# A change to a kernel

A Trainium2 kernel in Tile. Each change is traced through the code before it is run; then its result is given, and at the end why.

## The inputs

From the reference program:

~~~python
D_MODEL = 1024
BATCH = 1
SEQ = 512
DEPTH = 1
CHUNK = 64
BAND_CHUNKS = 9
ATTN_HEADS = 8
HEAD_DIM = 64
ATTN_WIDTH = ATTN_HEADS * HEAD_DIM
POOL_WINDOWS = (2, 4, 8, 16)
POOL_GROUPS = len(POOL_WINDOWS)
POOL_WIDTH = D_MODEL // 2
POOL_GROUP_DIM = POOL_WIDTH // POOL_GROUPS
MAX_REL_DIST = 256
N_REL = 2 * MAX_REL_DIST + 1
D_FF = 2816
CONV_WIDTH = 3
N_BRANCH = 2
IN_WIDTH = 3 * ATTN_WIDTH + POOL_WIDTH + N_BRANCH * D_MODEL
EPS = 1e-6
D_MIX = D_MODEL
D_PLE = 256
DA = D_MIX // 2
HA = 4
DA_V = DA // HA
DA_QK = DA_V // 2
DB = D_MIX - DA
HB = 16
DB_H = DB // HB
D_IN = 3 * DA + 3 * DB
GRID_W = 64
WIN_R = 8
WIN_C = 16
Q_COLS = 16
K_COLS = 32
ROPE_THETA = 10000.0
Q_BLOCK = 128
NEG = -1e30
N_GROUPS = 4
EXPERTS_PER_GROUP = 8
N_EXPERTS = N_GROUPS * EXPERTS_PER_GROUP
TOP_K = 2
D_EXPERT = 512
MOE_BLOCK = 128
_drawn_inputs = setup_inputs
def setup_inputs(seed=0):
    out = dict(first_inputs(seed))
    for name, value in second_inputs(seed + 1).items():
        if name != "x":
            out[name + "_2"] = value
    return out
def setup_inputs(seed=0):
    import zlib
    import numpy as np
    out = dict(_drawn_inputs(seed))
    spreads = {}
    factors = {'b_gate': 7.363,
     'rel_bias': 3.162,
     'conv_b': 3.314,
     'g_mix_2': 3.873,
     'g_qa_2': 4.955,
     'g_ka_2': 4.646,
     'lam_q1_2': 3.019,
     'g_sub_2': 5.012,
     'g_qb_2': 8.0,
     'g_kb_2': 8.0,
     'rpb_2': 5.716,
     'g_ffn_2': 3.219,
     'g_plg_2': 32.985,
     'g_ple_2': 35.725}
    for name, (base, spread) in spreads.items():
        noise = np.random.default_rng([zlib.crc32(name.encode()), seed]).standard_normal(out[name].shape)
        drawn = base * np.exp(spread * noise) if base else spread * noise
        out[name] = __import__('jax').numpy.asarray(drawn.astype(out[name].dtype))
    for name, factor in factors.items():
        out[name] = (out[name] * factor).astype(out[name].dtype)
    return out
~~~

## The kernel

This version passes the check below. Parts that the changes do not touch are left out, as marked.

~~~python
import math
from collections import deque
from contextlib import ExitStack
import numpy as np
import concourse.bacc as bacc
import concourse.bass as bass
import concourse.tile as tile
from concourse import bass_utils, mybir
F32 = mybir.dt.float32
F32R = mybir.dt.float32r
AF = mybir.ActivationFunctionType
OP = mybir.AluOpType
AX = mybir.AxisListType
PSUM = bass.MemoryType.PSUM
P = 128
S = 512
D = 1024
KC = D // P
D_FF = 2816
NF = D_FF // P
NEG = -1e30
EPS = 1e-6
LAM_INIT = 0.8 - 0.6 * math.exp(-0.3 * 0)
N_EXP = 32
SLOTS = 64
RING_A, RING_B, ONCE = 8, 4, 4
# ... lines 27 to 35 stand in the diff
def _tiles(w, order):
    k, n = w.shape
    t = w.reshape(k // P, P, n // P, P)
    ks = np.array([a for a, _ in order])
    ms = np.array([b for _, b in order])
    t = t[ks, :, ms, :]
    t = t.reshape(-1, 8, P, P).transpose(0, 2, 1, 3)
    return np.ascontiguousarray(t.reshape(-1, P, 8 * P))
def _m_major(k, ms):
    return [(kk, m) for m in ms for kk in range(k)]
def _k_major(k, ms):
    return [(kk, m) for kk in range(k) for m in ms]
_COLS = {}
def _col_layout():
    at = 0
# ... lines 51 to 59 left out
def _cst_layout():
    at = 0
    for name, n in (
        ("ident", 128), ("tri", 128), ("iota64", 64), ("invc", 64), ("b64", 8),
# ... lines 64 to 69 left out
def _constants():
    f = np.float32
    c = {}
    c["ident"] = np.eye(P, dtype=f)
# ... lines 74 to 88 left out
def _na_index():
    r, cl, kr, kc = np.meshgrid(np.arange(8), np.arange(16), np.arange(8), np.arange(32), indexing="ij")
    res = []
    for j in (0, 1, 3):
        c = 16 * j + cl
        cs = np.clip(c - 8, 0, 48)
# ... lines 95 to 102 left out
def _layout(inputs):
# ... lines 104 to 108 left out
    pT = a["p_2"][0, 0].T
    L["pT"] = np.ascontiguousarray(pT.reshape(2, P, S).transpose(1, 0, 2))
    def cols(v):
        return v.reshape(-1, P).T
# ... lines 113 to 115 left out
    parts = {
# ... lines 117 to 120 left out
        "gsub": cols(a["g_sub_2"][0]), "gqb": cols(np.tile(a["g_qb_2"][0], 4)), "gkb": cols(np.tile(a["g_kb_2"][0], 4)),
# ... lines 122 to 138 left out
    ao, po = a["w_attn_out"][0], a["w_pool_out"][0]
# ... lines 140 to 142 left out
    at = []
# ... lines 144 to 146 left out
    at = []
# ... lines 148 to 160 left out
def _r(ap):
    return ap.bitcast(F32)
# ... lines 163 to 171 left out
def _drain(gen):
    for _ in gen:
        pass
class Prog:
    def __init__(self, tc, A, ctx, stop=None):
        self.tc, self.nc, self.A, self.ctx, self.stop = tc, tc.nc, A, ctx, stop
        nc = self.nc
        self.cp = ctx.enter_context(tc.tile_pool(name="cp", bufs=1))
        self.base = ExitStack()
        self.ring = self.base.enter_context(tc.tile_pool(name="ring", bufs=4))
        self.hls = [self.base.enter_context(tc.tile_pool(name="hl", bufs=2))]
        self.nk = self.base.enter_context(tc.tile_pool(name="nk", bufs=2))
# ... lines 184 to 197 left out
        self.ident = self.cst("ident")
        self.ones = self.cp.tile([P, P], F32, name="ones")
# ... lines 200 to 207 left out
    def psum(self, mm, at):
        if self.psx is not None:
            self.psx.close()
        self.psx = ExitStack()
        self.n_mm = mm
        self.pd = self.psx.enter_context(self.tc.tile_pool(name=f"pd{mm}", bufs=mm, space=PSUM))
        self.pa = self.psx.enter_context(self.tc.tile_pool(name=f"pa{mm}", bufs=at, space=PSUM))
    def name(self, s):
        self.n += 1
        return f"{s}_{self.n}"
    def ps(self, tag="mm", shape=(P, S)):
        pool = self.pd if tag == "mm" else self.pa
        return pool.tile(list(shape), F32, tag=tag, name=self.name(tag))
    def stream(self, name, fine=0):
        ap = self.A[name]
        raws, halves = {}, {}
        def load(i):
            if i not in raws:
                raws[i] = self.ring.tile([P, 1024], F32, tag="raw", name=self.name("raw"))
                for s in (slice(0, 512), slice(512, 1024)) if i < fine else (slice(0, 1024),):
                    self.nc.sync.dma_start(raws[i][:, s], ap[i][:, s])
            return raws[i]
        def half(i, pin=False):
            if i not in halves:
                halves[i] = self.split_w(load(i), i < fine, pin)
            return halves[i]
# ... lines 234 to 240 left out
        tile_of.load = load
        tile_of.half = half
        return tile_of
    def split_w(self, raw, fine=False, pin=False):
        hl = self.hls[self.nhl // 2 % len(self.hls)]
        self.nhl += 1
        hi = hl.tile([P, 8, P], F32R, tag="wh", name=self.name("wh"))
        lo = hl.tile([P, 8, P], F32R, tag="wl", name=self.name("wl"))
        h2, l2 = hi.rearrange("p a b -> p (a b)"), lo.rearrange("p a b -> p (a b)")
        for s in (slice(0, 512), slice(512, 1024)) if fine else (slice(0, 1024),):
            i = self.nc.scalar.copy(h2[:, s], raw[:, s])
            j = self.nc.vector.tensor_sub(l2[:, s], raw[:, s], _r(h2)[:, s])
            if pin:
# ... lines 254 to 259 stand in the diff
        mm(out, w[0], x[1], start=False, stop=False)
        mm(out, w[1], x[0], start=False, stop=last)
    def dense(self, w, x, jobs, group=1, hooks=None, spare=0):
        jobs, tags = list(jobs), ["mm"] * min(group, self.n_mm) + ["at"] * (max(group - self.n_mm, 0) + spare)
        while jobs:
            now, jobs = jobs[:group], jobs[group:]
            pss = [self.ps(tags.pop(0) if tags else "mm") for _ in now]
            for h, s in enumerate(HALVES if hooks else (FULL,)):
                for k in range(now[0][1]):
                    xk = [t[:, s] for t in x(k)]
                    for (t0, n, _), ps in zip(now, pss):
                        self.mm3(ps[:, s], w(t0 + k), xk, k == 0, k == n - 1)
                        yield 650.0
# ... lines 273 to 275 left out
            for (_, _, put), ps in zip(now, pss):
                put(ps)
    def dense_halves(self, w, x, jobs, hook):
        pss = [self.ps() for _ in jobs]
# ... lines 280 to 286 left out
    def dense_tok(self, w, x, t0, put):
        pv = [self.ps() for _ in range(3)] + [self.ps("at")]
        mm = self.nc.tensor.matmul
        for k in range(KC):
            wr = w.row(t0 + 4 * k, 4)
            for b in range(4):
                xh, xl = (t[:, b * P : (b + 1) * P] for t in x(k))
                mm(pv[b], xh, wr[0], start=k == 0, stop=False)
                mm(pv[b], xl, wr[0], start=False, stop=False)
                mm(pv[b], xh, wr[1], start=False, stop=k == KC - 1)
                yield 650.0
        for b in range(4):
            put(b, pv[b])
    def dense_pairs(self, w, x, t0, put, tags, hooks=(None, None)):
        mm = self.nc.tensor.matmul
        for h in range(2):
            pv = [self.ps(t) for t in tags[h]]
            for k in range(KC):
                wr = w.row(t0 + 4 * k, 4)
                for i, ps in enumerate(pv):
                    xh, xl = (t[:, (2 * h + i) * P : (2 * h + i + 1) * P] for t in x(k))
# ... lines 308 to 314 left out
    def split(self, src, hi, lo, scale=None):
# ... lines 316 to 322 left out
    def scaled(self, at, name, c, n=1):
# ... lines 324 to 326 left out
    def ssq(self, pool=None, acc=None):
        nc, pool = self.nc, pool or self.nk
        if acc is None:
            acc = pool.tile([P, S], F32, tag="sqacc", name=self.name("sqacc"), bufs=1)
        last = {}
        def add(chunk, c, s=FULL):
# ... lines 333 to 342 left out
            ps = self.ps("at")[:, : s.stop - s.start]
# ... lines 344 to 347 left out
    def ssq_cols(self, by_token):
        nc, sums, sqs = self.nc, {}, []
        def add(chunk, c, s):
            if c == 0:
                sums[s.start] = self.ps("at")
            n = s.stop - s.start
            if c % 2 == 0:
                sqs.append(self.nk.tile([P, S], F32, tag="sq", name=self.name("sq"), bufs=3))
# ... lines 356 to 366 left out
            ps = self.ps("at")
# ... lines 368 to 374 left out
    def rstd(self, out, ps, n, pool=None, exact=False, tmp=None, unit=1.0, pin=False, behind=False):
# ... lines 376 to 382 left out
        nc.scalar.activation(out, out, AF.Exp, scale=-0.5)
# ... lines 384 to 391 left out
    def bridge(self, h, src, g, resid, xh, xl, gname, add=None, between={}):
# ... lines 393 to 420 left out
        ps = self.ps("at")
# ... lines 422 to 424 left out
    def block1(self):
        tc, nc, A = self.tc, self.nc, self.A
        self.hlx, ctx, first = ExitStack(), ExitStack(), ExitStack()
        self.hls.append(self.hlx.enter_context(tc.tile_pool(name="hl2", bufs=2, side="right")))
        mid = first.enter_context(tc.tile_pool(name="mid1", bufs=4, side="right"))
        big = ctx.enter_context(tc.tile_pool(name="big1", bufs=3))
        wk = first.enter_context(tc.tile_pool(name="wk1", bufs=2))
# ... lines 432 to 435 left out
        def A_(tag, n, name):
            return wk.tile([P, n], F32, tag=tag, name=name, bufs=2)
        w = self.stream("w_in", 1)
        xh, xl = bigt("xh"), bigt("xl")
        xc = []
        warm = self.ps("at")
# ... lines 442 to 453 left out
        add, done = self.ssq()
# ... lines 455 to 468 left out
        _drain(self.dense(w, x, [(m * 8, KC, put_qk(m)) for m in range(8)], group=3))
        _drain(self.dense_tok(w, x, 64, lambda b, ps: nc.scalar.activation(v[:, b], ps, AF.Copy, scale=r1t[:, b : b + 1])))
# ... lines 471 to 488 left out
                sc = self.ps("at")
# ... lines 490 to 502 left out
        def attention():
            both, prs = [], {0: scores(0)}
            yield 4000.0
            for h in range(8):
# ... lines 507 to 509 left out
                pr, pTs = prs.pop(h), []
                for kb in range(4):
                    pt = self.ps("at")
# ... lines 513 to 515 left out
                    pT = A_(f"p{kb}", n, f"pT{h}_{kb}")
# ... lines 517 to 520 left out
                if h % 2:
                    po = self.ps("at")
# ... lines 523 to 530 left out
        hb = wk.tile([P, 16], F32, tag="hb", name="hb", bufs=1)
# ... lines 532 to 534 left out
        def put_u(g):
            def put(ps):
                W = POOL_W[g]
                up = wk.tile([P, 16 + S], F32, tag="up", name=f"up{g}")
# ... lines 539 to 541 left out
                while sh < W:
                    nxt = wk.tile([P, 16 + S], F32, tag="win", name=f"win{g}_{sh}")
# ... lines 544 to 559 left out
        def side():
# ... lines 561 to 565 left out
        _drain(fill)
        self.log_exp_set()
        ph, pl = midt("ph", F32R), midt("pl", F32R)
# ... lines 569 to 572 left out
            ps = self.ps("at")
# ... lines 574 to 586 left out
        for m in range(KC):
            for j, (hi, lo) in enumerate(((oh, ol), (ph, pl))):
                _drain(self.dense(w, lambda k: (hi[:, k], lo[:, k]), [(m * 8 + j * 4, 4, put_y(m, j))]))
# ... lines 590 to 593 left out
        add, done = self.ssq()
# ... lines 595 to 603 left out
        _drain(self.dense(w, y, jobs[:5], group=3))
# ... lines 605 to 611 left out
        self.xhl = lambda i: (xp.tile([P, KC, S], F32R, tag="xh", name=f"xh{i}"), xp.tile([P, KC, S], F32R, tag="xl", name=f"xl{i}"))
# ... lines 613 to 615 left out
    def ffn(self):
        tc, nc, A = self.tc, self.nc, self.A
        ctx = ExitStack()
        act = ctx.enter_context(tc.tile_pool(name="act2", bufs=12))
        wk = ctx.enter_context(tc.tile_pool(name="wk2", bufs=2))
        xh, xl = self.xhl(1)
        add, done = self.ssq_cols(False)
# ... lines 623 to 662 left out
        def put_f(half, m):
            def put(ps, s=FULL):
                if half == 0:
                    nc.scalar.copy(f[:, m], ps)
# ... lines 667 to 670 left out
        for half in range(2):
            jobs = [(m * 16 + j * 8, KC, put_up(m, j)) for m in range(half * 11, half * 11 + 11) for j in range(2)]
            for n, _ in enumerate(self.dense(wu, lambda k: (xh[:, k], xl[:, k]), jobs, group=3, hooks=None if half else hooks, spare=0 if half else 2)):
# ... lines 674 to 679 left out
            if not half:
                _drain(self.dense(wd, a, jobs, group=3))
        _drain(self.dense(wd, a, jobs[:6], group=3))
        self.gp = self.scaled(8, "nffnpost", -0.5 / D, 8)
        rp = self.rp = self.nk.tile([P, S], F32, tag="r", name="rfp")
        self.dense_halves(wd, a, jobs[6:], lambda: self.rstd(rp[:, HALVES[0]], donef(HALVES[0]), D))
        self.rstd(rp[:, HALVES[1]], donef(HALVES[1]), D)
        ctx.close()
    def ple(self, T, gp):
        nc = self.nc
        t = self.mp.tile([P, 4, D], F32, name="plew", tag="hnh")
        w, pT = t[:, 0:2].rearrange("p a (b c) -> p (a b) c", c=P), t[:, 2].rearrange("p (b s) -> p b s", s=S)
        nc.sync.dma_start(pT, self.A["pT"])
        for i in range(2):
            nc.sync.dma_start(t[:, i], self.A["w_ple"][i])
        yield
        self.pn = []
        sums = self.rple = T("rple", tag="xs", bufs=1, pool=gp)
        for m in range(KC):
            if m % 4 == 0:
# ... lines 700 to 706 stand in the diff
            else:
                sq = T(f"plq{m}")
                nc.scalar.activation(sq, ps, AF.Square)
# ... lines 710 to 716 stand in the diff
        tc, nc, A = self.tc, self.nc, self.A
        left, right, work, first = ExitStack(), ExitStack(), ExitStack(), ExitStack()
        pv = left.enter_context(tc.tile_pool(name="pv3", bufs=1))
        mid = left.enter_context(tc.tile_pool(name="mid3", bufs=2))
        op = work.enter_context(tc.tile_pool(name="op3", bufs=1))
        wk = work.enter_context(tc.tile_pool(name="wk3", bufs=2))
        xh, xl = self.xhl(2)
        add, done = self.ssq_cols(True)
        w = self.stream("w_in2")
        bridge = lambda h, between={}: self.bridge(h, self.f, self.gp, self.xT, xh, xl, "gmix", None, between)
        w.half(0)
        bridge(0, {0: lambda: w.half(1, True), 2: lambda: w.half(2, True)})
        oh, ol = ({1: op.tile([P, 4, S], F32R, name=n + "1")} for n in ("oh", "ol"))
        def midt(n, dt=F32):
            return mid.tile([P, 4, S], dt, tag="mid", name=n)
        def T(n, name, dt=F32):
            return hp[0].tile([P, n], dt, tag="t", name=name, bufs=5)
        def H(tag, name, bufs=2):
            return hp[0].tile([P, S], F32, tag=tag, name=name, bufs=bufs)
        def one(name, n=1, bufs=1):
            return wk.tile([P, n], F32, tag=name.split("_")[0], name=name, bufs=bufs)
        ropeg = wk.tile([P, 384], F32, tag="rope", name="rope", bufs=1)
# ... lines 739 to 742 left out
        c2 = -0.5 / D
        gqb = self.scaled(25, "gqb", 32.0 ** -0.5 * -0.5 / 32)
        gkb = self.scaled(26, "gkb", -0.5 / 32)
        turn = {}
        for i in range(2):
            g = ropeg[:, 256 + 64 * i : 320 + 64 * i]
            t = wk.tile([P, 2, 4, 64], F32, tag=f"turn{i}", name=f"turn{i}", bufs=1)
            for o in range(2):
                for f, c in ((0, 1.0), (1, 1.0 if o else -1.0)):
                    nc.vector.scalar_tensor_tensor(
                        t[:, f, :, 32 * o : 32 * o + 32], rope[:, f], c * (-0.5 if i else 0.5 * 64.0**-0.5) / 64,
                        g[:, 32 * (o ^ f) : 32 * (o ^ f) + 32].unsqueeze(1).to_broadcast([P, 4, 32]), OP.mult, OP.mult,
                    )
            turn[i] = t
        sums, r2t, ebs = one("sums", 4), one("r2t", 4), {n: one(f"eb{n}", 4) for n in (32, 64)}
# ... lines 758 to 763 left out
        def after0():
# ... lines 765 to 767 left out
            hp.append(first.enter_context(tc.tile_pool(name="hp3", bufs=2, side="right")))
# ... lines 769 to 773 left out
        waiting = deque()
        def heads(name, n, finish, tables=None):
            k = S // n
            v = lambda t: t.rearrange("p (h d) -> p h d", d=n)
            def put(h, pss):
# ... lines 779 to 791 left out
                for i, ps in enumerate(pss):
                    y = H("hy", f"y{name}{h}{i}", 3)
                    nc.vector.tensor_mul(v(y), v(ps), q[:, i * k : (i + 1) * k].unsqueeze(2).to_broadcast([P, k, n]))
                    if tables is not None:
                        cs, sn = (tables[:, f, 2 * h + i].unsqueeze(1).to_broadcast([P, k, n]) for f in range(2))
# ... lines 797 to 801 left out
                    waiting.append((finish, 2 * h + i, y))
            return put
        def turned(finish, b, y):
            pt = self.ps("at")
# ... lines 806 to 842 left out
        _drain(project([
# ... lines 844 to 856 left out
        def n_scores(c, j):
# ... lines 858 to 868 left out
            for hp in range(2):
                s = T(512, f"s{c}{j}{hp}")
                z = one(f"zb_{c}{j}{hp}", 2, 4)
                sc = self.ps("at")
                for e in range(2):
                    hh = hp * 2 + e
                    hs = slice(32 * hh, 32 * hh + 32)
                    cs = slice(256 * e, 256 * e + 256)
# ... lines 877 to 883 left out
                for e in range(2):
                    cs = slice(256 * e, 256 * e + 256)
# ... lines 886 to 888 left out
        def n_transposes(c, j, ss):
            pT = []
            for half in range(2):
                pt = self.ps("at")
# ... lines 893 to 899 left out
        def n_values(c, j, pT):
            po = self.ps("at")
# ... lines 902 to 931 left out
        _drain(fill)
# ... lines 933 to 939 left out
        def T(n, name, dt=F32):
            return dp.tile([P, n], dt, tag="t", name=name)
# ... lines 942 to 952 left out
                sc = self.ps("at")
# ... lines 954 to 964 left out
            pt = self.ps("at")
# ... lines 966 to 987 left out
            pt = self.ps("at")
# ... lines 989 to 992 left out
        def differential():
# ... lines 994 to 1001 left out
            for n in range(16):
                h, i = n // 4, n % 4
                if i == 0:
                    heads[h] = self.ps("at"), one(f"ds_{h}", 4, 2), one(f"dss_{h}", 4, 2)
# ... lines 1006 to 1011 left out
                if i == 3 and norms:
                    _drain(norms.popleft())
# ... lines 1014 to 1016 left out
            _drain(norms.popleft())
# ... lines 1018 to 1025 left out
        _drain(fill)
# ... lines 1027 to 1036 left out
        _drain(out_part(0, 4, put_x))
        left.close()
        self.base.close()
    def first_max(self, pool, out, vals, mx, n, iota, name):
# ... lines 1041 to 1044 left out
        first = pool.tile([P, 4], F32, tag="fm", name=name + "f", bufs=4)
        nc.vector.tensor_reduce(first, c, AX.X, OP.min)
        nc.vector.tensor_tensor(out, c, first.unsqueeze(2).to_broadcast([P, 4, n]), OP.is_equal)
    def open_moe(self):
        tc, nc = self.tc, self.nc
        self.moex = ExitStack()
        mp = self.mp = self.moex.enter_context(tc.tile_pool(name="mp", bufs=1, side="right"))
        self.ringa = self.moex.enter_context(tc.tile_pool(name="ringa", bufs=RING_A, side="right"))
        self.wkx = ExitStack()
        self.wk = self.wkx.enter_context(tc.tile_pool(name="wk4", bufs=1, side="right"))
        self.wrt = self.wk.tile([P, KC, 36], F32, name="wrt")
        nc.gpsimd.dma_start(self.wrt.rearrange("p a b -> p (a b)"), self.A["w_rt"])
        self.loaded, self.experts = 0, {}
        self.hnh = mp.tile([P, 4, D], F32R, name="hnh", tag="hnh")
        self.hnl = mp.tile([P, 4, D], F32R, name="hnl", tag="hnl")
        self.load_pieces(RING_A)
        self.lg = self.ps("at")
        self.sqx = self.wk.tile([P, 2, S], F32, name="sqx")
        self.late, self.lows = [], []
# ... lines 1064 to 1067 left out
        return pool.tile(shape, dt, tag="raw", name=name)
    def load_pieces(self, upto):
        while self.loaded < min(upto, 6 * N_EXP):
            i, self.loaded = self.loaded, self.loaded + 1
            e, n, h = ORDER[i]
            k = 2 if n == "w2_2" else 4
            shape, name = [P, k, 2048 // k], f"{n}_{e}_{h}"
            if i < len(FIRST):
                t = getattr(self, FIRST[i]).tile(shape, F32, tag="raw", name=name)
            else:
                t = self.piece(shape, name)
            self.nc.sync.dma_start(t, self.A[n][e].rearrange("(p h k) n -> h p k n", p=P, k=k)[h])
            self.experts.setdefault(e, {}).setdefault(n, []).append(t)
    def tokens(self, m):
        nc, wk = self.nc, self.wk
# ... lines 1083 to 1098 left out
        def rows():
            pt = self.ps("at")
# ... lines 1101 to 1111 left out
        self.late = [logits, rows]
    def route(self, st):
        tc, nc, A = self.tc, self.nc, self.A
        mp, wk = self.mp, self.wk
        posm = mp.tile([P, 4, N_EXP], F32, name="posm")
        wt = mp.tile([P, 4, N_EXP, 2], F32, name="wt")
# ... lines 1118 to 1120 left out
        def t4(name, n=0):
            return wk.tile([P, 4, n] if n else [P, 4], F32, name=name)
# ... lines 1123 to 1127 left out
        logits, rows = self.late
# ... lines 1129 to 1156 left out
            pp = self.ps("at")
# ... lines 1158 to 1165 left out
        pq = self.ps("at")
# ... lines 1167 to 1188 left out
        nc.vector.tensor_mul(q4(wt[:, :, :, 0]), bg(w8), ogb)
        pc = self.ps("at")
        for a in range(4):
            nc.tensor.matmul(pc[:, :N_EXP], one16, s16[:, a], start=a == 0, stop=a == 3)
        nc.vector.tensor_copy(cnt, pc[:, :N_EXP])
        nc.vector.tensor_reduce(cmax, pc[:, :N_EXP], AX.X, OP.max)
        yield
    def moe(self):
# ... lines 1197 to 1199 left out
        self.ringb = rb.enter_context(tc.tile_pool(name="ringb", bufs=RING_B))
        self.slots = deque([self.ringa] * RING_A + [self.ringb] * RING_B)
        gp = rb.enter_context(tc.tile_pool(name="gp5", bufs=2))
        once = ExitStack()
        self.once = once.enter_context(tc.tile_pool(name="once", bufs=ONCE))
        self.load_pieces(len(FIRST))
        routing = self.route(st)
        next(routing)
        hnh, hnl = self.hnh, self.hnl
        posm, wt, cnt, cmax = st
        HG = 4
        n = HG * SLOTS
        GS, XS = {}, {}
        def onehot(hg, each=None):
            e0 = hg * HG
            GS[hg] = []
            for b in range(4):
                if b and each is not None:
                    next(each)
                g = gp.tile([P, n], F32R, name=f"G{hg}{b}", tag="G", bufs=8)
                nc.vector.tensor_tensor(
                    g.rearrange("p (e s) -> p e s", e=HG), self.cst("iota64").unsqueeze(1).to_broadcast([P, HG, SLOTS]),
                    posm[:, b, e0 : e0 + HG].unsqueeze(2).to_broadcast([P, HG, SLOTS]), OP.is_equal,
                )
                GS[hg].append(g)
        def gather(hg):
            if hg not in GS:
                onehot(hg)
# ... lines 1228 to 1247 stand in the diff
        wk = ctx.enter_context(tc.tile_pool(name="wk5", bufs=2, side="right"))
# ... lines 1249 to 1299 stand in the diff
                nc.scalar.copy(ys, py[other])
# ... lines 1301 to 1315 stand in the diff
                ns = slice(nn * S, nn * S + S)
                self.split(y[:, ns], Yh[:, ns], Yl[:, ns])
# ... lines 1318 to 1325 stand in the diff
            cf = late[0].tile([P, N_EXP], F32, tag="cf", name="cf", bufs=1)
            need = late[0].tile([P, N_EXP, 8], mybir.dt.int32, tag="need", name="need", bufs=1)
            nc.vector.tensor_copy(cf, cnt)
            nc.vector.tensor_tensor(
                need, cf.unsqueeze(2).to_broadcast([P, N_EXP, 8]),
                self.cst("b64").unsqueeze(1).to_broadcast([P, N_EXP, 8]), OP.is_gt,
            )
            need = need.rearrange("p e b -> p (e b)")
            most = nc.values_load(cmax[0:1, 0:1], min_val=0, max_val=S)
            with tc.If(most > SLOTS):
                with tc.For_i(0, N_EXP, 1) as e:
                    with tc.For_i(1, 8, 1) as b:
# ... lines 1338 to 1340 left out
        def spill_block(e, b):
            one = bass.ds(e, 1)
            pc = late[0].tile([P, 4], F32, tag="pc", name="pc", bufs=1)
            wc = late[0].tile([P, 4, 2], F32, tag="wc", name="wc", bufs=1)
# ... lines 1345 to 1347 left out
            nc.vector.tensor_copy(wc.unsqueeze(2), wt[:, :, one])
            g = T("Gs", n=4 * SLOTS, dt=F32R, tag="Gs", bufs=1)
            v = lambda t: t.rearrange("p (b s) -> p b s", b=4)
            nc.vector.tensor_tensor(
                v(g), self.cst("iota64").unsqueeze(1).to_broadcast([P, 4, SLOTS]),
                pc.unsqueeze(2).to_broadcast([P, 4, SLOTS]), OP.is_equal,
            )
            xs = T("xss", n=D, tag="Y", bufs=2)[:, :S]
            ps = self.ps("at")
            for f in range(KC):
                fs, cs = slice(f * P, (f + 1) * P), slice(f * SLOTS, (f + 1) * SLOTS)
                for q in range(4):
                    nc.tensor.matmul(ps[:, cs], hnh[:, q, fs], v(g)[:, q], start=q == 0, stop=False)
                    nc.tensor.matmul(ps[:, cs], hnl[:, q, fs], v(g)[:, q], start=False, stop=q == 3)
            nc.scalar.copy(xs, ps)
            po = self.ps("at")
            for q in range(4):
                nc.tensor.transpose(po[:SLOTS, q * P : (q + 1) * P], v(_r(g))[:, q], self.ident)
            OT = T("OTs", dt=F32R, tag="OT", bufs=2)
            nc.vector.tensor_copy(OT[:SLOTS], po[:SLOTS])
            ps = self.ps("at")
            for q in range(4):
                nc.tensor.matmul(ps[:SLOTS, :2], v(_r(g))[:, q], wc[:, q], start=q == 0, stop=q == 3)
            rs = T("rss", p=SLOTS, n=2, tag="rs", bufs=3)
            nc.vector.tensor_copy(rs, ps[:SLOTS, :2])
            hs = []
            for n_ in ("w1_2", "w3_2"):
                src = A[n_][one].rearrange("o (p k) n -> k p (o n)", p=P)
                ph = self.ps()
                for k in range(KC):
                    w = T(f"{n_}s{k}")
                    nc.gpsimd.dma_start(w, src[k])
                    nc.tensor.matmul(ph[:SLOTS], xs[:, k * SLOTS : (k + 1) * SLOTS], w, start=k == 0, stop=k == KC - 1)
                hs.append(ph)
            h = T("hs")
            nc.scalar.activation(h[:SLOTS], hs[0][:SLOTS], AF.Silu, scale=rs[:, 1:2])
            nc.vector.scalar_tensor_tensor(h[:SLOTS], hs[1][:SLOTS], rs[:, 0:1], h[:SLOTS], OP.mult, OP.mult)
# ... lines 1385 to 1391 stand in the diff
            src = A["w2_2"][one].rearrange("o (p k) n -> k p (o n)", p=P)
            for nn in range(2):
                ns = slice(nn * S, nn * S + S)
                py = self.ps()
                for k in range(4):
                    w = T(f"w2s{nn}{k}")
                    nc.gpsimd.dma_start(w, src[k][:, ns])
                    nc.tensor.matmul(py[:SLOTS], hT[:, k * SLOTS : (k + 1) * SLOTS], w, start=k == 0, stop=k == 3)
                self.split(py[:SLOTS], Yh[:SLOTS, ns], Yl[:SLOTS, ns])
            for f in range(KC):
                ps = self.ps("at")
                yh, yl = (y.rearrange("q (p f) -> q f p", f=KC)[:SLOTS, f] for y in (Yh, Yl))
# ... lines 1404 to 1457 stand in the diff
    def tail(self, last, T, gp):
        nc, A = self.nc, self.A
        xh = self.mp.tile([P, 4, D], F32R, name="txh", tag="hnh").rearrange("p a (b s) -> p (a b) s", s=S)
        xl = self.mp.tile([P, 4, D], F32R, name="txl", tag="hnl").rearrange("p a (b s) -> p (a b) s", s=S)
        raws, halves = {}, {}
        def raw(i):
            raws[i] = self.piece([P, 2, D], f"plg{i}")
            nc.sync.dma_start(raws[i], A["w_plg"][2 * i : 2 * i + 2].rearrange("i p n -> p i n"))
        def half(i, pin=False):
            if i not in halves:
                t = halves[i] = self.piece([P, 2, D], f"plgs{i}", F32R)
                raw = raws[i // 2][:, i % 2]
                hi, lo = nc.scalar.copy(t[:, 0], raw), nc.vector.tensor_sub(t[:, 1], raw, _r(t[:, 0]))
                if pin:
                    self.tc.keep_in_program_order(hi)
                    self.tc.keep_in_program_order(lo)
            return halves[i]
        def w(t):
            v = half(t // 8)
            return v[:, 0, t % 8 * P : (t % 8 + 1) * P], v[:, 1, t % 8 * P : (t % 8 + 1) * P]
        raw(0)
        raw(1)
        yield
# ... lines 1481 to 1488 stand in the diff
            sqs[c] = acc if c == 0 else T(f"tsq{c}")
            nc.scalar.activation(sqs[c], self.xT[:, c], AF.Square)
            if 1 < c:
                nc.vector.tensor_add(acc, acc, sqs[c - 1])
        for c, _ in enumerate(last[0]):
            self.split(self.xT[:, c], xh[:, c], xl[:, c], scale=self.par("gplg", c))
            if c < 2:
                half(c + 1)
            else:
                square(c - 2)
        square(KC - 2)
        square(KC - 1)
        before = sqs[KC - 1]
        raw(2)
        raw(3)
        def norm():
            ps = self.ps("at")
            nc.tensor.matmul(ps, self.ones, acc, start=True, stop=False)
            nc.tensor.matmul(ps, self.ones, before, start=False, stop=True)
            self.log_exp_set()
            self.rstd(r, ps, D, None, tmp=T("tn"))
            self.scaled(16, "gple", self.rstd(rp, self.rple, D, None, tmp=T("tp"), behind=True), 8)
        cr = -0.5 / D
        def put(m):
            def put_(ps, s=FULL):
                t = T(f"sg{m}")
                pt = pn[m // 4][:, m % 4]
                if s.start == 0:
                    nc.vector.scalar_tensor_tensor(pt, pt, self.gs[:, 16 + m : 17 + m], rp, OP.mult, OP.mult)
                nc.vector.scalar_tensor_tensor(t[:, s], ps[:, s], cr, r[:, s], OP.mult, OP.mult)
                nc.scalar.activation(t[:, s], t[:, s], AF.Sigmoid)
                nc.vector.tensor_mul(t[:, s], t[:, s], pt[:, s])
# ... lines 1521 to 1523 left out
        x = lambda k: (xh[:, k], xl[:, k])
        jobs = [(m * 8, KC, put(m)) for m in range(KC - 1)]
        for i, _ in enumerate(self.dense(w, x, jobs, group=3)):
# ... lines 1527 to 1564 left out
~~~

## The check

Each version is built for the chip and then run in the instruction-level simulator with its race detector on. The run must end, and the outputs must be finite and agree with the reference within bounds. A version can fail by a data race, a semaphore race, a deadlock, NaN or inf, wrong values, a read of memory that it has not written, or a refusal by the build. The simulator fills memory that was never written with NaN and refuses most reads of bytes that still belong to an earlier tile. Tile gives a tile its slot at its first write; tiles of one tag take their slots in the order in which the code first writes them, while other ready work may be reordered; a deadlock over slots is found when the kernel is built.

## Change 1, to the kernel above

~~~diff
--- before.py
+++ after.py
@@ -27,9 +27,9 @@
 FIRST = ["ringa"] * RING_A + ["once"] * ONCE + ["ringb"] * RING_B
 _up = lambda e: [(e, n, h) for n in ("w1_2", "w3_2") for h in range(2)]
 _down = lambda e: [(e, "w2_2", h) for h in range(2)]
-ORDER = _up(0) + _down(0) + _up(2)[:2] + _up(1) + _up(2)[2:] + _down(1)
-for _e in range(3, N_EXP + 1):
-    ORDER += (_up(_e) if _e < N_EXP else []) + _down(_e - 1)
+ORDER = _up(0) + _down(0) + _down(1) + _up(1) + _up(2) + _up(3)
+for _e in range(2, N_EXP, 2):
+    ORDER += _down(_e) + _down(_e + 1) + (_up(_e + 2) + _up(_e + 3) if _e + 2 < N_EXP else [])
 POOL_W = (2, 4, 8, 16)
 FULL = slice(0, S)
 HALVES = (slice(0, S // 2), slice(S // 2, S))
@@ -254,6 +254,10 @@
                 self.tc.keep_in_program_order(i)
                 self.tc.keep_in_program_order(j)
         return hi, lo
+    def mm(self, *args, **kw):
+        return self.tc.keep_in_program_order(self.nc.tensor.matmul(*args, **kw))
+    def tr(self, *args, **kw):
+        return self.tc.keep_in_program_order(self.nc.tensor.transpose(*args, **kw))
     def mm3(self, out, w, x, first, last):
         mm = self.nc.tensor.matmul
         mm(out, w[0], x[0], start=first, stop=False)
@@ -700,7 +704,7 @@
                 self.pn.append(self.piece([P, 4, S], f"pn{m // 4}", keep=True))
             ps = self.ps()
             for k in range(2):
-                nc.tensor.matmul(ps, w[:, 2 * m + k], pT[:, k], start=k == 0, stop=k == 1)
+                self.mm(ps, w[:, 2 * m + k], pT[:, k], start=k == 0, stop=k == 1)
             nc.scalar.copy(self.pn[m // 4][:, m % 4], ps)
             if m == 0:
                 nc.scalar.activation(sums, ps, AF.Square)
@@ -710,7 +714,7 @@
                 nc.vector.tensor_add(sums, sums, sq)
             yield
         ps = self.ps()
-        nc.tensor.matmul(ps, self.ones, sums, start=True, stop=True)
+        self.mm(ps, self.ones, sums, start=True, stop=True)
         nc.scalar.copy(sums, ps)
         yield
     def block2(self):
@@ -1228,20 +1232,21 @@
             G = GS[hg]
             xs = XS[hg] = (late[0] if hg % 2 else gp).tile([P, KC, n], F32, tag="xs", name=f"xs{hg}", bufs=1)
             for f2 in range(KC // 2):
-                ps = self.ps("at")
+                ps = self.ps()
                 for q in range(2):
                     f = 2 * f2 + q
                     for b in range(4):
                         fs = slice(f * P, (f + 1) * P)
-                        nc.tensor.matmul(ps[:, q * n : (q + 1) * n], hnh[:, b, fs], G[b], start=b == 0, stop=False)
-                        nc.tensor.matmul(ps[:, q * n : (q + 1) * n], hnl[:, b, fs], G[b], start=False, stop=b == 3)
-                nc.scalar.copy(xs[:, 2 * f2 : 2 * f2 + 2].rearrange("p a b -> p (a b)"), ps)
-                yield 1750.0
+                        self.mm(ps[:, q * n : (q + 1) * n], hnh[:, b, fs], G[b], start=b == 0, stop=False)
+                        self.mm(ps[:, q * n : (q + 1) * n], hnl[:, b, fs], G[b], start=False, stop=b == 3)
+                    if q:
+                        nc.scalar.copy(xs[:, 2 * f2 : 2 * f2 + 2].rearrange("p a b -> p (a b)"), ps)
+                    yield
         late = []
         onehot(0, routing)
         first = gather(0)
-        next(first)
-        next(first)
+        for _ in range(4):
+            next(first)
         _drain(routing)
         self.wkx.close()
         ctx = ExitStack()
@@ -1249,51 +1254,64 @@
         def T(name, p=P, n=S, dt=F32, tag="t", bufs=3, pool=None):
             pool = pool or (wk if tag in ("t", "h", "rs") else late[0])
             return pool.tile([p, n], dt, tag=tag, name=name, bufs=bufs)
-        def factors(out, g, e):
+        wt4 = T("wt4", n=4 * N_EXP * 4, dt=F32R, tag="wt4", bufs=1, pool=wk).rearrange("p (b e c l) -> p b e c l", b=4, c=2, l=2)
+        wf = wt.rearrange("p b e c -> p (b e c)")
+        wh, wl = (wt4[:, :, :, :, i].rearrange("p b e c -> p (b e c)") for i in range(2))
+        nc.vector.tensor_copy(wh, wf)
+        nc.vector.tensor_sub(wl, wf, _r(wh))
+        RS, HS, Y, OTS = {}, {}, {}, {}
+        cols = lambda pr: slice(pr % 2 * P, pr % 2 * P + P)
+        halves = lambda q: (slice(64 * q, 64 * q + 64), slice(64 - 64 * q, 128 - 64 * q))
+        def factors(pr):
+            ps = self.ps("at")
             for b in range(4):
-                nc.tensor.matmul(out, _r(g[b]), wt[:, b, e].rearrange("p e c -> p (e c)"), start=b == 0, stop=b == 3)
+                w = wt4[:, b, 2 * pr : 2 * pr + 2].rearrange("p e c l -> p (e c l)")
+                self.mm(ps[:, :8], GS[2 * pr // HG][b][:, cols(pr)], w, start=b == 0, stop=b == 3)
+            rs = RS[pr] = T(f"rs{pr}", n=2, tag="rs", bufs=3)
+            for q in range(2):
+                mine, _ = halves(q)
+                nc.vector.tensor_reduce(rs[mine], ps[mine, 4 * q : 4 * q + 4].rearrange("p (c l) -> p c l", l=2), AX.X, OP.add)
         def up(e):
             W, xs, el = self.experts[e], XS[e // HG], e % HG
-            hs = []
+            pr, q = e // 2, e % 2
+            mine, other = halves(q)
+            if q == 0:
+                HS[pr] = T(f"h{pr}", tag="h", bufs=1)
+            h = HS[pr]
             for n_ in ("w1_2", "w3_2"):
-                if hs:
-                    ps = self.ps("at")
-                    factors(ps[:SLOTS, :2], [g[:, el * SLOTS : (el + 1) * SLOTS] for g in GS[e // HG]], slice(e, e + 1))
-                    rs = T(f"rs{e}", p=SLOTS, n=2, tag="rs", bufs=3)
-                    nc.vector.tensor_copy(rs, ps[:SLOTS, :2])
                 ph = self.ps()
                 for k in range(KC):
                     rows = slice(64 * (k % 2), 64 * (k % 2) + 64)
-                    nc.tensor.matmul(
+                    self.mm(
                         ph[rows], xs[:, k, el * SLOTS : (el + 1) * SLOTS], W[n_][k // 4][:, k % 4], start=k < 2, stop=k >= KC - 2
                     )
-                t = T(f"hb{e}{n_}", p=64)
-                nc.scalar.copy(t, ph[64:128])
-                a = T(f"ha{e}{n_}", p=64, tag="t" if hs else "h", bufs=3 if hs else 2)
-                nc.vector.tensor_add(a, t, ph[0:64])
-                hs.append(a)
-            nc.scalar.activation(hs[0], hs[0], AF.Silu, scale=rs[:, 1:2])
-            nc.vector.scalar_tensor_tensor(hs[0], hs[1], rs[:, 0:1], hs[0], OP.mult, OP.mult)
-            return hs[0]
-        Y = {}
-        def down(e, h):
-            W, q = self.experts[e], e % 2
+                t = T(f"hb{e}{n_}")
+                nc.scalar.copy(t[mine], ph[other])
+                a = T(f"ha{e}{n_}") if n_ == "w3_2" else h
+                nc.vector.tensor_add(a[mine], t[mine], ph[mine])
+                if e == 0 and n_ == "w1_2":
+                    factors(0)
+            rs = RS[pr]
+            nc.scalar.activation(h[mine], h[mine], AF.Silu, scale=rs[mine, 1:2])
+            nc.vector.scalar_tensor_tensor(h[mine], a[mine], rs[mine, 0:1], h[mine], OP.mult, OP.mult)
+        def turn(pr):
+            pt, h = self.ps("at"), HS.pop(pr)
+            for k in range(4):
+                self.tr(pt[:, k * P : (k + 1) * P], h.rearrange("q (p k) -> q k p", k=4)[:, k], self.ident)
+            hT = HS[pr, "T"] = T(f"hT{pr}", tag="hT", bufs=1)
+            nc.scalar.copy(hT, pt)
+        def down(e):
+            W, pr, q = self.experts[e], e // 2, e % 2
             if q == 0:
-                Y[e // 2] = T(f"Y{e}", n=D, tag="Y", bufs=2)
-            y = Y[e // 2]
-            pt = self.ps("at")
-            for k in range(4):
-                nc.tensor.transpose(pt[:, k * SLOTS : (k + 1) * SLOTS], h.rearrange("q (p k) -> q k p", k=4)[:, k], self.ident[:64, :64])
-            hT = T(f"hT{e}", n=4 * SLOTS, tag="hT", bufs=2)
-            nc.vector.tensor_copy(hT, pt[:, : 4 * SLOTS])
-            yield
-            mine, other = slice(64 * q, 64 * q + 64), slice(64 - 64 * q, 128 - 64 * q)
+                Y[pr] = T(f"Y{pr}", n=D, tag="Y", bufs=2)
+            y, hT = Y[pr], HS[pr, "T"]
+            mine, other = halves(q)
             for nn in range(2):
                 py = self.ps()
                 for k in range(4):
                     rows = slice(64 * (k % 2), 64 * (k % 2) + 64)
-                    nc.tensor.matmul(
-                        py[rows], hT[:, k * SLOTS : (k + 1) * SLOTS], W["w2_2"][k // 2][:, k % 2, nn * S : (nn + 1) * S],
+                    self.mm(
+                        py[rows], hT[:, k * P + 64 * q : k * P + 64 * q + 64], W["w2_2"][k // 2][:, k % 2, nn * S : (nn + 1) * S],
                         start=k < 2, stop=k >= 2,
                     )
                 ys = y[mine, nn * S : (nn + 1) * S]
@@ -1301,15 +1319,13 @@
                 nc.vector.tensor_add(ys, ys, py[mine])
         def back(pr):
             g = GS[2 * pr // HG]
-            cs = slice((pr % 2) * P, (pr % 2) * P + P)
             po = self.ps("at")
             for b in range(4):
-                nc.tensor.transpose(po[:, b * P : (b + 1) * P], _r(g[b])[:, cs], self.ident)
-            OT = T(f"OT{pr}", dt=F32R, tag="OT", bufs=2)
-            nc.vector.tensor_copy(OT, po)
-            return OT
-        def combine(pr, OT):
-            y = Y.pop(pr)
+                self.tr(po[:, b * P : (b + 1) * P], _r(g[b])[:, cols(pr)], self.ident)
+            OTS[pr] = T(f"OT{pr}", dt=F32R, tag="OT", bufs=2)
+            nc.scalar.copy(OTS[pr], po)
+        def combine(pr):
+            y, OT = Y.pop(pr), OTS.pop(pr)
             Yh = T(f"Yh{pr}", n=D, dt=F32R, tag="Yh", bufs=1)
             Yl = T(f"Yl{pr}", n=D, dt=F32R, tag="Yl", bufs=1)
             for nn in range(2):
@@ -1318,8 +1334,8 @@
             yield
             for f in range(KC):
                 ps = self.ps("at")
-                nc.tensor.matmul(ps, Yh.rearrange("q (p f) -> q f p", f=KC)[:, f], OT, start=True, stop=False)
-                nc.tensor.matmul(ps, Yl.rearrange("q (p f) -> q f p", f=KC)[:, f], OT, start=False, stop=True)
+                self.mm(ps, Yh.rearrange("q (p f) -> q f p", f=KC)[:, f], OT, start=True, stop=False)
+                self.mm(ps, Yl.rearrange("q (p f) -> q f p", f=KC)[:, f], OT, start=False, stop=True)
                 nc.vector.tensor_add(self.xT[:, f], self.xT[:, f], ps)
                 yield
         def spill():
@@ -1385,7 +1401,7 @@
             pt = self.ps("at")
             for k in range(4):
                 nc.tensor.transpose(pt[:, k * SLOTS : (k + 1) * SLOTS], h[:SLOTS].rearrange("q (p k) -> q k p", k=4)[:, k], self.ident[:SLOTS, :SLOTS])
-            hT = T("hTs", n=4 * SLOTS, tag="hT", bufs=2)
+            hT = T("hTs", n=4 * SLOTS, tag="hT", bufs=1)
             nc.vector.tensor_copy(hT, pt[:, : 4 * SLOTS])
             Yh = T("Yhs", n=D, dt=F32R, tag="Yh", bufs=1)
             Yl = T("Yls", n=D, dt=F32R, tag="Yl", bufs=1)
@@ -1404,54 +1420,55 @@
                 nc.tensor.matmul(ps, yh, OT[:SLOTS], start=True, stop=False)
                 nc.tensor.matmul(ps, yl, OT[:SLOTS], start=False, stop=True)
                 nc.vector.tensor_add(self.xT[:, f], self.xT[:, f], ps)
+        def some(gen, n):
+            for _ in range(n):
+                if next(gen, "end") == "end":
+                    return
         _drain(first)
-        nxt, last = iter(()), [None]
+        self.psum(5, 3)
+        last = [None]
         tail = self.tail(last, T, gp)
-        h, pend, ots = None, None, {}
         side = self.ple(T, gp)
-        SIDE = {25: 1, 27: 2, 28: 3, 29: 3, 31: 1}
-        for e in range(N_EXP + 1):
-            if e < N_EXP:
-                self.load_pieces(6 * e + len(FIRST) - (0 if e < 2 else ONCE))
-                if e == 2:
-                    nxt = gather(1)
-                elif e and e % HG == 0 and e + HG < N_EXP:
-                    nxt = gather(e // HG + 1)
-                h2 = up(e)
-                if e == 2:
-                    self.psum(5, 3)
-                if e == 1:
-                    once.close()
-                    late.append(ctx.enter_context(tc.tile_pool(name="wk6", bufs=1)))
-                if e in (2, 24, 25):
-                    next(nxt)
-                if e != 1:
-                    next(nxt, None)
-                if e == 3:
-                    next(nxt)
-                for _ in range(SIDE.get(e, 0)):
-                    next(side)
-                if e == N_EXP - 1:
-                    next(tail)
-            if e:
-                d = down(e - 1, h)
-                next(d)
-                if pend is not None:
-                    _drain(pend)
-                    pend = None
-                if e % 2 and e > 1:
-                    ots = back((e - 1) // 2)
-                if e == N_EXP:
-                    next(tail)
-                _drain(d)
-                if e == 1:
-                    ots = back(0)
-                if (e - 1) % 2:
-                    pend = last[0] = combine((e - 1) // 2, ots)
-                    next(pend)
-            if e == HG - 1:
+        used = [0]
+        def load(n):
+            used[0] += n
+            self.load_pieces(len(FIRST) + used[0] - (2 if used[0] > 6 * N_EXP - 4 * 6 else 0))
+        up(0)
+        load(4)
+        up(1)
+        once.close()
+        late.append(ctx.enter_context(tc.tile_pool(name="wk6", bufs=1)))
+        nxt, pend = iter(()), iter(())
+        for pr in range(N_EXP // 2):
+            if pr % 2 == 0 and (pr // 2 + 1) * HG < N_EXP:
+                nxt = gather(pr // 2 + 1)
+            more = nxt if pr < N_EXP // 2 - 2 else side
+            for i in range(4):
+                some(pend, 2)
+                some(more, 0 if i % 2 and pr == N_EXP // 2 - 1 else 1)
+                if i == (1 if pr else 2):
+                    turn(pr)
+            back(pr)
+            if 2 * pr + 2 < N_EXP:
+                factors(pr + 1)
+            if pr == N_EXP // 2 - 1:
+                next(tail)
+            for e in (2 * pr, 2 * pr + 1):
+                down(e)
+                load(2)
+            pend = combine(pr)
+            next(pend)
+            if pr % 2 == 1 and (pr // 2 + 2) * HG < N_EXP:
+                onehot(pr // 2 + 2)
+            for e in (2 * pr + 2, 2 * pr + 3):
+                if e < N_EXP:
+                    up(e)
+                    load(4)
+            if pr == 1:
                 spill()
-            h = h2
+        last[0] = pend
+        some(side, 6)
+        next(tail)
         _drain(tail)
         ctx.close()
         rb.close()
@@ -1481,8 +1498,8 @@
         pn = self.pn
         yield
         half(0, True)
-        acc = T("tacc", tag="h", bufs=2)
-        r = T("tr", tag="h", bufs=2)
+        acc = T("tacc", tag="Y", bufs=2)
+        r = T("tr", tag="Y", bufs=2)
         rp = T("rp", tag="OT", bufs=2)
         sqs = {}
         def square(c):
~~~

### Trace

1. Hunks in order.
- `ORDER`: new sequence of weight pieces into `ringa` (8), `once` (4), `ringb` (4), tag `raw`.
- `mm`, `tr`: matmul and transpose pinned in program order.
- `ple`: two matmul sites use `self.mm`.
- `gather`: PSUM tag `at` becomes `mm`; 8 yields instead of 4; four `next(first)`.
- New `wt4` (F32R, `[P, 512]`, pool `wk5`), views `wh`, `wl`; `factors(pr)` per pair writes `ps[:, :8]` and reduces into `rs` `[128, 2]`; `up` writes one half of a shared `h` (tag `h`, bufs 1); new `turn` (tag `hT`, bufs 1, `[128, 512]`); `down` reads `hT` at `k * P + 64 * q`.
- `back`, `combine`: `OTS` dictionary, ScalarE copy into `OT`, pinned matmuls.
- `spill_block`: `hTs` with bufs 1.
- Main loop: per pair, `self.psum(5, 3)` earlier, `load(n)` counter, `spill()` at `pr == 1`.
- `tail`: `acc`, `r` move to tag `Y` (bufs 2).

2. `ORDER` count: 4+2+2+4+4+4 = 20; e = 2..28 gives 14 × 12 = 168; e = 30 gives 4; total 192 = `6 * N_EXP`. Placement: pieces 0-7 (up0, down0, down1) in `ringa`, 8-11 (up1) in `once`, 12-15 (up2) in `ringb`. `once.close()` follows `up(1)`, the only reader of 8-11.

3. Is each piece traced before its use? Start: 16 loaded. `up(0)`, `load(4)`: used 4, upto 20 (up3 = 16-19). pr 0: `down(0)` → 22, `down(1)` → 24, `up(2)` → 28, `up(3)` → 32. pr 1 needs down2 = 20, 21, down3 = 22, 23, up4 = 24-27, up5 = 28-31, all present. After pr p, used = 4 + 12(p+1). After pr 12 used is 160, upto 176. pr 13: 178, 180, 184 (used 168, not above 168), then used 172 → 16+172−2 = 186. pr 14: `down(28)` used 174 → 188, `down(29)` → 190; `up(30)` needs 180-183, then upto 194 is capped to 192; `up(31)` needs 184-187. pr 15 needs 188-191. Every key exists on time.

4. Ring slots: if `piece` rotates 12 slots, piece 16 follows 0 (up0, read), 20 follows 4 (down0, read just before `load(2)`), 22 follows 6, 24-27 follow 12-15 (up2), 28-31 follow 16-19. From there piece i replaces i − 12, already consumed. The two `keep=True` pieces `pn0`, `pn1` arrive in pr 14 at i = 1 and pr 15 at i = 2; `raw(0)`, `raw(1)` in pr 15. The body of `piece` is left out, so the last rotation cannot be followed.

5. `wt4` layout: strides b 128, e 4, c 2, l 1; `wh` and `wl` are step-2 views of 256 elements at offsets 0 and 1. `wf` comes from `wt`, one of whose writers, `tensor_mul(q4(wt[:, :, :, 0]), ...)`, lies in `route`, drained before. Both halves are written by `tensor_copy(wh, wf)` and `tensor_sub(wl, wf, _r(wh))` before `factors(0)`. Elements are 4 bytes, aligned as the Trainium skill's "SBUF — State Buffer" requires. Whether the builder accepts a stepped F32R output is not decided by any printed line.

6. `factors(pr)`: lhsT `G[b][:, cols(pr)]` is `[128, 128]` F32R; rows 0-63 are slots of expert 2pr, rows 64-127 of 2pr+1. The moving operand is 8 contiguous F32R columns (e, c, l). One group, `start=b == 0`, one bank. For q = 1 the reduce reads `ps[64:128, 4:8]`, sums over l, writes `rs[64:128]`: hi + lo of expert 2pr+1. `factors(0)` runs inside `up(0)` before the Silu; `factors(pr + 1)` precedes `up(2pr+2)`. Tag `rs` holds at most two live tiles of three.

7. Does `GS[(2pr+2) // HG]` exist? pr 0: `gather(1)` starts at i = 0 and calls `onehot(1)`. pr 1: `factors(2)` reads `GS[1]`. `onehot(2)` at pr 1 reuses the 4 slots of `GS[0]` (bufs 8), whose last reader `back(1)` is earlier in the same trip. `onehot(7)` comes at pr 11, `gather(7)` at pr 12. Each gather has 8 yields, taken 4 in pr even and 4 in pr odd; the last copy precedes the eighth yield, so `xs` is whole before `up(2pr+2)` at odd pr. `xs2` in `gp` is first written in pr 2, after `up(3)` finished `xs0`.

8. PSUM in `gather`: the yield between q = 0 and q = 1 lets other matmuls in, on other tiles and banks. The q = 1 `start` clears bits of a finished q = 0 group; the Trainium skill's "PSUM — Partial Sum Buffer" says only bits are cleared, so the copy reads both. Slots: one `mm` held of 5; `at` (3) carries combine, `turn`, `back`, `factors`, each released by an evacuation traced right after it. With `rs` reduce and `OT` copy on separate tiles, no bank is shared.

9. `up`: groups on rows 0-63 and 64-127 occupy different quadrants. `tensor_add(a[mine], t[mine], ph[mine])` has one SBUF input and one PSUM input. `scalar_tensor_tensor(h[mine], a[mine], rs[mine, 0:1], h[mine])` has all SBUF inputs starting at partition 0 or all at 64, meeting the start-partition check in the Trainium skill's "VectorE: DVE Perf Modes". Unwritten halves of `t` and `a` are not read. `turn(pr)` reads all 128 rows of `h`, written by q = 0 and q = 1. `h{pr+1}` is first written after `turn(pr)`.

10. `hT` column k·128 + token; `down` takes 64q..64q+64 of each block, the tokens of expert e. `combine(pr−1)` has 8 steps left, taken 2 × 4 in trip pr, so its matmuls end before `combine(pr)` rewrites `Yh`. `OT` alternates in 2 slots.

11. `spill()` at pr 1, with `combine(1)` pending: its splits already wrote `Yh1`, `Yl1` (bufs 1), and its matmuls are traced after `spill()`, in pr 2. `spill_block` allocates `Yhs`, `Yls` with `tag="Yh"`, `bufs=1`, inside `tc.If`, which is scheduled as one unit. `Yhs` is written after `Yh1` in code order and needs its slot. `Yh1` is released only after the `self.mm` reads in pr 2. Those reads are traced after the block. In the old loop at e = 3: `pend = combine(0)` from e = 2 is drained by `_drain(pend)`, and `(e - 1) % 2` is 0, so nothing was pending at `spill()`. Now the slot is held across the block. If the eight pinned matmul pairs cannot move ahead of the `If`, the block waits on them and they wait on the block: a cycle over slots. They carry `keep_in_program_order`, and all their pinned predecessors (`up(5)`) precede the `If`; but the code places them after the block that needs their slot.

12. Other spill tags: `h4/5` tile (tag `h`) is untouched, `hs` uses `t`; `xss` on `Y`: `Y1` is freed by the splits; `OTs` takes the slot beside `OT1`; `hTs` follows `down(3)`. Only `Yh`/`Yl` conflict.

13. `side`: 11 yields; pr 14 takes 4, pr 15 takes 2, `some(side, 6)` the last 5 and the end. `plew` on tag `hnh` follows `gather(7)`, finished in pr 13. `tail`: `acc`, `r` on `Y` follow `Y14`, `Y15`, both split; `rp` sits beside `OT15`.

14. Weighing: the data paths close. The one structural fault is step 11, met at build regardless of data: `Yhs` and `Yls` inside the conditional block need single slots whose holders are last read by matmuls traced after it. A builder refusal of the stepped F32R view is possible but not shown. The forecast is a deadlock over slots at build.

Verdict before the run: it deadlocks (chance of passing: 24 in 100).

### Result

The version deadlocked.

~~~text
DeadlockException: Deadlock detected!
Tile G30_10131 (needed by I-10132, InstTensorTensor from kernel.py::1224) is waiting for a slot of tag 'G' of pool 'gp5' (bufs=8); all of that tag's slots are held by G10_9131, G11_9133, G12_9135, G13_9137, G20_9445, G21_9447, G22_9449, G23_9451.
Tile Yhs_9729 (needed by I-9542, BassTileConditionalBlock from kernel.py::1351) is waiting for a slot of tag 'Yh' of pool 'wk6' (bufs=1); all of that tag's slots are held by Yh1_9439.
Tile w2_2_6_0_9899 (needed by I-9900, InstDMACopy from kernel.py::1083) is waiting for a slot of tag 'raw' of pool 'ringa' (bufs=8); all of that tag's slots are held by w1_2_7_0_9516, w1_2_7_1_9518, w2_2_4_0_9417, w2_2_4_1_9419, w2_2_5_0_9435, w2_2_5_1_9437, w3_2_7_0_9520, w3_2_7_1_9522.
Tile w1_2_8_0_9955 (needed by I-9956, InstDMACopy from kernel.py::1083) is waiting for a slot of tag 'raw' of pool 'ringb' (bufs=4); all of that tag's slots are held by w1_2_6_0_9481, w1_2_6_1_9483, w3_2_6_0_9485, w3_2_6_1_9487.
Tile plew_12291 (needed by I-12292, InstDMACopy from kernel.py::696) is waiting for a slot of tag 'hnh' of pool 'mp' (bufs=1); all of that tag's slots are held by hnh_8538.
If the tiles on a line above must be live at the same time, raise bufs= for their tag or give some of them another tag.
  line 1576, in kernel: with tile.TileContext(nc) as tc:
~~~

## Trying a fix

Step 11 found it: the conditional block waits to write `Yhs` on tag `Yh` (bufs 1), held by `Yh1`, whose readers in `combine(1)` are traced only in trip 2, after `spill()`. The repair must trace those readers before the block; draining at the call keeps the single slot and adds no space.

~~~diff
--- before.py
+++ after.py
@@ -1466,4 +1466,5 @@
                     load(4)
             if pr == 1:
+                _drain(pend)
                 spill()
         last[0] = pend
~~~

All matmuls on `Yh1`, `Yl1` and `OT1` are now traced before the conditional block, so its slots can be released first. In trip 2 the exhausted `pend` makes `some` return, and each sum is still added to `xT` once. The waits on `G`, `raw` and `hnh` should follow from the block and vanish. Remaining risk: the late turnover of `raw` slots with `pn0` and `pn1`, and values or races that the deadlock hid. Chance of passing: 80 in 100.

The patched version passed the check.

The run confirms that tracing the rest of `combine(1)` before `spill()` breaks the cycle; the waits on `G`, `raw` and `hnh` went with it. The patch cures the fault for the check; the patched version was not run on a chip. It gives up interleaving those matmuls with `gather(2)` and `turn(2)` in trip 2. The word "must" in the try is too strong: the message itself offers more `bufs` for the tag, at the cost of space. Another place to mend would be to call `spill()` ahead of `pend = combine(pr)`. More `bufs` was not run.

## Why change 1 failed

The conditional block is ordered as one unit, so for each tag allocated inside it, the earlier tiles whose readers are traced after it and cannot move ahead of it must leave enough slots for the block's own tiles; with bufs=1 there may be no such earlier tile. The rule comes from the message and the code. Before the change the loop ran `_drain(pend)` at `e == 3` ahead of `spill()`, and `(e - 1) % 2` was 0 there, so nothing was pending.

On a chip. The build stops while the instructions are being ordered, so no program exists and nothing reaches a chip.

The trace in hindsight. The forecast was right, and step 11 decided it. Its doubt over whether the pinned matmuls could move ahead of the `If` is settled by the message: they did not.

Step 12 holds. Step 13 is false in its count: `ple` has 10 yields (one after the loads, eight in the `m` loop, one at the end), so after 4 in trip 14 and 2 in trip 15, `some(side, 6)` takes the last 4 and the end. Step 11 is false in saying that all pinned predecessors precede the `If`: in trip 2 the pinned matmuls of `gather(2)` and the transposes of `turn(2)` are traced between the pairs of `combine(1)`, after the block. Step 11 also gives `Yls` the tag `Yh`; the code gives it `Yl`, likewise with bufs=1. None of these slips changes the verdict.

Step 4 rested in part on the left-out body of `piece`; the patched version passed with the new `ORDER` and `load` counts as they are. The doubt in steps 5 and 14 about the stepped F32R views `wh`, `wl` is settled: the patched version keeps them.

To carry over. When a call that opens a `tc.If` block is moved relative to a half-run generator, list the tags allocated inside the block and count, for each, the earlier tiles that still have readers traced after it. Where those readers cannot move ahead of the block, those tiles must leave enough of the tag's slots for the block's own tiles; with bufs=1 no such earlier tile may remain.
